# A change to a kernel

A Trainium2 kernel in raw Bass. Each change is traced through the code before it is run; then its result is given, and at the end why.

## The inputs

From the reference program:

~~~python
D_MODEL = 1024
BATCH = 1
SEQ = 512
DEPTH = 2
ROPE_THETA = 10000.0
NORM_EPS = 1e-6
BRANCH_W = D_MODEL // 2
N_BRANCH = 3
GLA_HEADS = 4
GLA_DV = BRANCH_W // GLA_HEADS
GLA_DK = GLA_DV // 2
GLA_RANK = 16
GLA_TAU = 16.0
GLA_CHUNK = 64
GLA_QK_W = GLA_HEADS * GLA_DK
DIFF_HEADS = 4
DIFF_D = BRANCH_W // (2 * DIFF_HEADS)
DIFF_QK_W = DIFF_HEADS * 2 * DIFF_D
DIFF_QBLOCK = 128
DIL_HEADS = 8
DIL_HD = BRANCH_W // DIL_HEADS
DIL_W = DIL_HEADS * DIL_HD
DIL_PATTERNS = ((128, 1), (512, 4), (2048, 16))
DIL_QBLOCK = 64
IN_SPLITS = (
    GLA_QK_W, GLA_QK_W, BRANCH_W, BRANCH_W, GLA_RANK, GLA_RANK,
    DIFF_QK_W, DIFF_QK_W, BRANCH_W, BRANCH_W,
    DIL_W, DIL_W, BRANCH_W, BRANCH_W,
    N_BRANCH * D_MODEL,
)
IN_COLS = sum(IN_SPLITS)
kernel_name = "hybrid_gla_diff_dilated_encoder"
_drawn_inputs = setup_inputs
def setup_inputs(seed: int = 0) -> dict:
    key = jax.random.key(seed)
    ks = jax.random.split(key, 12)
    nrm = jax.random.normal
    return {
        "x": nrm(ks[0], (BATCH, SEQ, D_MODEL), jnp.float32),
        "norm_g": 1.0 + 0.02 * nrm(ks[1], (DEPTH, D_MODEL), jnp.float32),
        "w_in": nrm(ks[2], (DEPTH, D_MODEL, IN_COLS), jnp.float32) * D_MODEL ** -0.5,
        "gla_gate_up": nrm(ks[3], (DEPTH, 2, GLA_RANK, GLA_QK_W), jnp.float32) * GLA_RANK ** -0.5,
        "gla_gate_b": 0.02 * nrm(ks[4], (DEPTH, 2, GLA_QK_W), jnp.float32),
        "gla_norm_g": 1.0 + 0.02 * nrm(ks[5], (DEPTH, GLA_DV), jnp.float32),
        "diff_lambda": 0.1 * nrm(ks[6], (DEPTH, 4, DIFF_D), jnp.float32),
        "diff_norm_g": 1.0 + 0.02 * nrm(ks[7], (DEPTH, 2 * DIFF_D), jnp.float32),
        "w_branch": nrm(ks[8], (DEPTH, N_BRANCH, BRANCH_W, D_MODEL), jnp.float32) * BRANCH_W ** -0.5,
        "w_out": nrm(ks[9], (DEPTH, D_MODEL, D_MODEL), jnp.float32) * D_MODEL ** -0.5,
        "final_norm_g": 1.0 + 0.02 * nrm(ks[10], (D_MODEL,), jnp.float32),
    }
def setup_inputs(seed=0):
    import zlib
    import numpy as np
    out = dict(_drawn_inputs(seed))
    spreads = {}
    factors = {'gla_gate_b': 8.0, 'gla_norm_g': 6.054, 'diff_norm_g': 8.0, 'final_norm_g': 2.918}
    for name, (base, spread) in spreads.items():
        noise = np.random.default_rng([zlib.crc32(name.encode()), seed]).standard_normal(out[name].shape)
        drawn = base * np.exp(spread * noise) if base else spread * noise
        out[name] = __import__('jax').numpy.asarray(drawn.astype(out[name].dtype))
    for name, factor in factors.items():
        out[name] = (out[name] * factor).astype(out[name].dtype)
    return out
~~~

## The kernel

This version passes the check below. Parts that the changes do not touch are left out, as marked.

~~~python
import math
from contextlib import ExitStack
import numpy as np
import concourse.bass as bass
from concourse import mybir
F32 = mybir.dt.float32
F32R = mybir.dt.float32r
U32 = mybir.dt.uint32
ACT = mybir.ActivationFunctionType
ALU = mybir.AluOpType
AX_X = mybir.AxisListType.X
P = 128
DEPTH, S, D = 2, 512, 1024
KT = D // P
QB = S // P
NG = 4
DK, DV = 64, 128
RANK = 16
CH = 64
NC = S // CH
HD = 64
THETA, EPS = 10000.0, 1e-6
PATTERNS = ((128, 1), (512, 4), (2048, 16))
TAU = 16.0
TILES = ["v0", "v1", "v2", "v3", "a", "bq", "bk", "cq", "ck", "ag", "bg", "cg", "m0", "m1", "m2", "m3", "m4", "m5"]
NT = len(TILES)
T = {name: n for n, name in enumerate(TILES)}
UNIT_TILES = TILES[4:]
GU = 3 + len(UNIT_TILES)
ROWS_LAYER = 1 + NG * GU + 12 + 8
BRANCH_ROW, OUT_ROW = 1 + NG * GU, 1 + NG * GU + 12
RAW = 3
LOADS_FIRST = [len([n for n in range(4) if (n + 1) % RAW == s]) for s in range(RAW)]
LOADS_GROUP = [len(range(s, GU, RAW)) for s in range(RAW)]
LOADS_LAYER = [LOADS_FIRST[s] + NG * LOADS_GROUP[s] + len([c for c in range(3, 20) if (c + 2) % RAW == s]) for s in range(RAW)]
assert sum(LOADS_LAYER) == ROWS_LAYER
SLOT = [1, 2, 0, 3, 0, 1, 2, 3, 0, 1, 2, 3, 0, 1, 2, 0, 3]
VALUES = ["bv", "cv", "av"]
assert len(SLOT) == GU and (GU - 3) % RAW == 2
SPLIT = 4
OUT_SLOT = [3, 1, 2, 0]
BRANCH_SLOTS = 3
LAYER_TILES = 1 + NG * NT + 24 + 8
BRANCH_TILE, OUT_TILE = 1 + NG * NT, 1 + NG * NT + 24
FILLERS = ["cg", "m0", "m1", "m2", "m3", "m4", "m5"]
BY_DVE = ["ag", "bg", "cg"]
BY_ACT = [n for n in TILES if n not in BY_DVE]
C_GA, C_GD, C_DL, C_LI, NPAR = 0, 1, 2, 258, 260
class Signal:
    def __init__(self, sem, per, credit=0):
        self.sem, self.per, self.credit = sem, per, credit
    def at(self, n, k):
        return self.sem, n * self.per + (self.credit + k)
class Chain:
    def __init__(self, eng, steps, n):
        self.eng, self.steps, self.n, self.k = eng, steps, n, 0
    def did(self, ins):
        ins.then_inc(self.steps.sem, 1)
        self.k += 1
        return self.k
    def need(self, k):
        self.eng.wait_ge(*self.steps.at(self.n, k))
    def last(self):
        self.need(self.k)
    def close(self):
        assert self.k == self.steps.per, (self.k, self.steps.per)
def arrival(n):
    if n < 4:
        return (n + 1) % RAW, 0, n // RAW + 1
    if n < 4 + GU:
        s = (n - 4) % RAW
        return s, LOADS_GROUP[s], LOADS_FIRST[s] + (n - 4) // RAW + 1
    c = n - BRANCH_ROW
    s = (c + 2) % RAW
    return s, 0, LOADS_FIRST[s] + NG * LOADS_GROUP[s] + c // RAW
def sq_slot(e):
    return 0 if e == 0 else 1 + (e - 1) % 5
def freed_by(u):
    return 4 if u < 3 else T[UNIT_TILES[u - 3]] + 1
def q_of(n, head):
    return 6 * n + head
def high_of(n, head):
    return 6 * n + 2 + head
def low_of(n, head):
    return 6 * n + 4 + head
def unit_of(j):
    return j // 2 if j < 8 else j - 4
def build(nc, x_d, w_d, par_d, up_d, gain_d, cos_d, sin_d, lmask_d, cmask_d, gmask_d, ident_d, out_d, gate_d, xkeep_d):
    with ExitStack() as ctx:
        def sb(name, shape, dt=F32):
            return ctx.enter_context(nc.sbuf_tensor(name, shape, dt))
        def bank(name):
            return ctx.enter_context(nc.psum_tensor(name, [P, S], F32))
        def sig(name, per, credit=0):
            return Signal(ctx.enter_context(nc.semaphore(name)), per, credit)
# ... lines 96 to 100 left out
        hh = sb("hh", [P, KT, S], F32R)
        hl = sb("hl", [P, KT, S], F32R)
        y = sb("y", [P, 3 * NG, S])
        raw_w = sb("raw_w", [P, RAW, 8, P])
        wh = sb("wh", [P, SPLIT, 8, P], F32R)
        wl = sb("wl", [P, SPLIT, 8, P], F32R)
# ... lines 107 to 109 left out
        with nc.sbuf_tensor("group", [P, 3 * NG, S], F32) as group:
# ... lines 111 to 119 left out
        rx, attsum = rr[:, 0, :], rr[:, 1, :]
# ... lines 121 to 129 left out
        six = sb("six", [P, 6, S])
# ... lines 131 to 144 left out
        mean = sb("mean", [P, P], F32R)
        cst = sb("cst", [P, 2])
        gain = sb("gain", [P, (DEPTH + 1) * KT])
        rcol = sb("rcol", [P, QB])
        proj = [bank("proj0"), bank("proj1")]
        score = [bank("score0"), bank("score1")]
        turn = [bank("turn0"), bank("turn1")]
        obank, mbank = bank("obank"), bank("mbank")
# ... lines 153 to 161 left out
        tile_done = sig("tile_done", LAYER_TILES, LAYER_TILES)
        xsum_done = sig("xsum_done", 1)
# ... lines 164 to 173 left out
        xsq_done = sig("xsq_done", KT)
        xr_done = sig("xr_done", 1)
        rx_ready = sig("rx_ready", 1)
        act_pre = sig("act_pre", 1)
        xg_done = sig("xg_done", 3)
# ... lines 179 to 200 left out
        xacc_done = sig("xacc_done", KT - 2, 2 - KT)
# ... lines 202 to 210 left out
        w_ready = sig("w_ready", 12)
        y_read = sig("y_read", 3, 1)
        sq_low_done = sig("sq_low_done", 2)
        s_mean = sig("s_mean", 0)
        dve_grp = sig("dve_grp", 35)
        ab_normed = sig("ab_normed", 1)
        yl_ready = sig("yl_ready", 3 * NG)
        z_read = sig("z_read", 24, 6)
        mixed = sig("mixed", 8, 2)
        dve_mix = sig("dve_mix", 24)
        x_ready = sig("x_ready", 8, 8)
        out_ready = sig("out_ready", 5)
        split_done = sig("split_done", ROWS_LAYER, RAW)
        yh_ab = sig("yh_ab", 2 * NG)
        c_rotated = sig("c_rotated", 1)
        c_parts = sig("c_parts", 1)
        pool_grp = sig("pool_grp", 3)
        out_pool = sig("out_pool", 3)
        pool_high = sig("pool_high", ROWS_LAYER)
        swapped = sig("swapped", 2 * 64)
        gstored = [sig(f"gstored{s}", 3 * 16, 16) for s in range(2)]
        x_kept = sig("x_kept", 16)
        x_back = sig("x_back", 16)
        gloaded = [sig(f"gloaded{s}", 4 * 16) for s in range(2)]
        s_out = sig("s_out", 16)
        block = ctx.enter_context(nc.Block())
        def free_of(name, L, i):
            if name in BY_DVE:
                return dve_free.at(L, len(BY_DVE) * i + (BY_DVE.index(name) + 1))
            return act_free.at(L, len(BY_ACT) * i + (BY_ACT.index(name) + 1))
        def high_of_y(L, k):
            return yh_ab.at(L, k + 1) if k < 2 * NG else yh_c.at(L, k - 2 * NG + 1)
        tbanks = score + [obank]
        def uh(k):
            return yh[:, k, :]
        def ul(k):
            return yh[:, KT + k, :] if k < 4 else yl[:, (3, 4, 5, 9)[k - 4], :]
        def gain_of(n, k):
            return gain[:, n * KT + k:n * KT + k + 1]
        def rows_of(head):
            return slice(HD * head, HD * head + HD)
        def low_parts(eng, t, n, head):
            own, other = rows_of(head), rows_of(1 - head)
            return eng.tensor_tensor(yh[other, q_of(n, head):low_of(n, head) + 1:4, :], t[own, 0:2, :],
                                     yh[own, q_of(n, head):high_of(n, head) + 1:2, :].bitcast(F32), ALU.subtract)
        def apart(eng):
            eng.sem_inc(s_passed.sem, 1)
        @block.sync
        def _(sp):
            for n in range(4):
                t = slice(2 * n, 2 * n + 2)
                sp.dma_start(x[:, t, :], x_d[:, t, :]).then_inc(s_x[n].sem, 16)
            def unit(L, row, slot):
                sp.dma_start(raw_w[:, slot, :, :], w_d[L * ROWS_LAYER + row, :, :].rearrange(
                    "p (t c) -> p t c", c=P)).then_inc(loaded[slot].sem, 16)
            for L in range(DEPTH):
                sp.wait_ge(*y_read.at(L * NG, 0))
                sp.dma_start(par[:, :], par_d[L, :, :]).then_inc(s_par.sem, 16)
                for n in range(RAW if L == 0 else 0, RAW + 1):
                    sp.wait_ge(*split_done.at(L, n + 1 - RAW))
                    unit(L, n, arrival(n)[0])
                if L:
                    sp.wait_ge(*x_ready.at(L, 0))
                    sp.dma_start(xkeep_d, x[:, :, :]).then_inc(x_kept.sem, 16)
                with sp.Fori(0, NG) as i:
                    sp.wait_ge(*soft_ready.at(L * NG + i, 0))
                    sp.dma_start(up[:, :], up_d[L * NG + i, :, :]).then_inc(s_up.sem, 16)
                    for j in range(GU):
                        last = 4 + j - RAW if j >= RAW else 4 + max(n for n in range(GU) if n % RAW == j) - GU
                        sp.wait_ge(*split_done.at(L, i * GU + (last + 1)))
                        unit(L, i * GU + (4 + j), arrival(4 + j)[0])
                for row in range(BRANCH_ROW + RAW, ROWS_LAYER):
                    sp.wait_ge(*split_done.at(L, row - RAW + 1))
                    unit(L, row, arrival(row)[0])
                    if row == BRANCH_ROW + 8:
                        sp.wait_ge(*tile_done.at(L, BRANCH_TILE + 1))
                        if L:
                            sp.wait_ge(*x_kept.at(0, 16))
                        sp.dma_start(x[:, :, :], xkeep_d if L else x_d).then_inc(x_back.sem, 16)
            for k in (3, 0, 4, 5, 1, 6, 7, 2):
                if k >= 3:
                    sp.wait_ge(*out_ready.at(0, k - 2))
                else:
                    sp.wait_ge(*out_pool.at(0, k + 1))
                sp.dma_start(out_d[:, k, :], y[:, k, :]).then_inc(s_out.sem, 16)
            sp.wait_ge(*s_out.at(0, 16 * KT))
        @block.gpsimd
        def _(pool):
            pool.sem_inc(split_done.sem, RAW)
            def split_high(L, i, n, slot, free):
                s, per_group, count = arrival(n)
                src = raw_w[:, s, :, :]
                pool.wait_ge(*loaded[s].at(L, 16 * (i * per_group + count)))
                pool.wait_ge(*tile_done.at(L, free))
                apart(pool)
                pool.tensor_scalar(wh[:, slot, :, :], src, 1.0, 1.0, ALU.mult, ALU.mult).then_inc(pool_high.sem, 1)
            def split_low(L, i, n, slot):
                src = raw_w[:, arrival(n)[0], :, :]
                pool.wait_ge(*pool_high.at(L, i * GU + (n + 1)))
                apart(pool)
                for k in range(0, KT, KT // 2):
                    half = slice(k, k + KT // 2)
                    ins = pool.tensor_tensor(wl[:, slot, half, :], src[:, half, :], wh[:, slot, half, :].bitcast(F32), ALU.subtract)
                ins.then_inc(split_done.sem, 1)
            def split(L, i, n, slot, free):
                split_high(L, i, n, slot, free)
                split_low(L, i, n, slot)
            for L in range(DEPTH):
                pool.wait_ge(*loaded[arrival(0)[0]].at(L, 16 * arrival(0)[2]))
                pool.wait_ge(*tile_done.at(L, OUT_TILE + 5 - LAYER_TILES))
                apart(pool)
                pool.tensor_scalar(wh[:, OUT_SLOT[0], :, :], raw_w[:, arrival(0)[0], :, :], 1.0, 1.0, ALU.mult, ALU.mult).then_inc(pool_high.sem, 1)
                pool.wait_ge(*pool_high.at(L, 1))
                apart(pool)
                rest_cols = slice(2 * RANK, 4 * RANK)
                pool.tensor_tensor(wh[:, OUT_SLOT[0], :, rest_cols], raw_w[:, arrival(0)[0], :, rest_cols],
                                   wh[:, OUT_SLOT[0], :, rest_cols].bitcast(F32), ALU.subtract).then_inc(split_done.sem, 1)
                if L == 0:
                    for n in range(1, 4):
# ... lines 330 to 336 left out
                def tiles(i):
                    G = L * NG + i
                    grp = Chain(pool, pool_grp, G)
                    for u in range(4, GU):
                        if u == 3 + UNIT_TILES.index("m1"):
# ... lines 342 to 346 left out
                            apart(pool)
                            pool.tensor_tensor(raw[:, :, :], raw[:, :, :], rot[:, :, :], ALU.add).then_inc(c_rotated.sem, 1)
                        if u == 3 + UNIT_TILES.index("m2"):
                            pool.wait_ge(*qk_high.at(G, 4))
                            pool.wait_ge(*split_done.at(L, i * GU + (u + 1)))
                            apart(pool)
                            grp.did(low_parts(pool, raw, 1, 0))
# ... lines 354 to 367 left out
                tiles(NG - 1)
                for c in range(12):
                    if c == BRANCH_SLOTS:
                        pool.wait_ge(*ab_normed.at((L + 1) * NG, 0))
                        apart(pool)
                        for k in range(2 * NG):
                            pool.tensor_scalar(yh[:, k, :], y[:, k, :], 1.0, 1.0, ALU.mult, ALU.mult).then_inc(yh_ab.sem, 1)
                    last = (NG - 1) * NT + 1 + freed_by(GU - 4 + c) if c < BRANCH_SLOTS else BRANCH_TILE + 2 * (c - BRANCH_SLOTS + 1)
                    split(L, 0, BRANCH_ROW + c, SLOT[c % BRANCH_SLOTS], last)
                for o in range(8):
                    last = BRANCH_TILE if o == 0 else BRANCH_TILE + 2 * (9 + o) if o < SPLIT else OUT_TILE + o - SPLIT + 1
                    split(L, 0, OUT_ROW + o, OUT_SLOT[o % SPLIT], last)
            for k in range(3):
                pool.wait_ge(*rx_ready.at(DEPTH, 1))
                pool.wait_ge(*xg_done.at(0, k + 1))
                apart(pool)
                pool.tensor_tensor(y[:, k, :], x[:, k, :], rx, ALU.mult).then_inc(out_pool.sem, 1)
        @block.scalar
        def _(act):
            act.sem_inc(act_free.sem, 2)
            act.sem_inc(wt_ready.sem, 1)
            act.sem_inc(soft_ready.sem, 1)
            for s in range(2):
                act.sem_inc(gstored[s].sem, 16)
            act.dma_start(gain[:, :], gain_d).then_inc(s_gain.sem, 16)
            for n in range(RAW):
                slot = arrival(n)[0]
                act.dma_start(raw_w[:, slot, :, :], w_d[n, :, :].rearrange("p (t c) -> p t c", c=P)).then_inc(loaded[slot].sem, 16)
            act.wait_ge(*s_init.at(0, 1))
            def high_unscaled(n, e):
                act.wait_ge(*x_ready.at(n - 1, e + 1))
                act.activation(uh(e), x[:, e, :], ACT.Copy, scale=gain_of(n, e)).then_inc(uh_ready.sem, 1)
            def square_of_x(n, e):
                act.wait_ge(*x_ready.at(n - 1, e + 1))
                if e >= 6:
                    act.wait_ge(*(xacc_done.at(n, e - 5) if n else xpart_done.at(0, e - 4)))
                act.activation(six[:, sq_slot(e), :], x[:, e, :], ACT.Square).then_inc(xsq_done.sem, 1)
            def rsqrt_of_x(n):
                act.wait_ge(*(xsum_done.at(n - 1, 1) if n else xpart_done.at(0, KT)))
                act.activation(rx, mbank[:, :], ACT.Ln, bias=cst[:, 0:1], scale=P / D).then_inc(act_pre.sem, 1)
                act.wait_ge(*act_pre.at(n, 1))
                act.activation(mbank[:, :], rx, ACT.Exp, scale=-0.5).then_inc(xr_done.sem, 1)
                act.activation(rx, rx, ACT.Exp, scale=-0.5).then_inc(rx_ready.sem, 1)
            for e in range(KT):
                act.wait_ge(*s_x[e // 2].at(0, 16))
# ... lines 413 to 419 left out
            for L in range(DEPTH):
                rsqrt_of_x(L)
                def high_scaled(*tiles):
                    for k in tiles:
                        act.wait_ge(*t_ready.at(L, k + 1))
                        act.activation(hh[:, k, :], tbanks[k % 3][:, :], ACT.Copy).then_inc(hh_ready.sem, 1)
                high_scaled(0, 1, 2, 3, 4, 5)
                def load_gates(d):
                    for s in range(2):
                        act.wait_ge(*gstored[s].at((L + 1) * NG, 0))
                    act.dma_start(gates[:, d % 2, :, :], gate_d[3 * d:3 * d + 3, :, :].rearrange(
                        "g p s -> p g s")).then_inc(gloaded[d % 2].sem, 16)
                def group(i, first):
                    G = L * NG + i
                    grp = Chain(act, act_grp, G)
                    def have(name):
                        act.wait_ge(*tile_done.at(L, i * NT + (T[name] + 2)))
                    def free(ins):
                        return ins.then_inc(act_free.sem, 1)
                    def values_out(b):
                        have(f"v{b}")
                        free(act.activation(v[:, b, :], proj[b % 2][:, 0:3 * P], ACT.Copy, scale=rcol[:, b:b + 1] if first else 1.0))
# ... lines 442 to 459 left out
                    def unrotated(m, name):
                        have(name)
                        free(act.activation((raw_b if name[0] == "b" else raw)[:, m, :], proj[T[name] % 2][:, :], ACT.Copy, scale=(HD ** -0.5, 1.0)[m]))
                    def decays():
                        act.wait_ge(*cum_ready.at(G, 1))
                        act.activation(qhat, cum, ACT.Exp, scale=1 / TAU).then_inc(decay_done.sem, 1)
                        act.activation(rest, rest, ACT.Exp, scale=1 / TAU).then_inc(decay_done.sem, 1)
                        act.activation(decay[:, :], total[:, :], ACT.Exp, scale=1 / TAU).then_inc(decay_done.sem, 1)
                        act.wait_ge(*decay_done.at(G, 1))
                        act.activation(cum, cum, ACT.Exp, scale=-1 / TAU).then_inc(decay_done.sem, 1)
                    def gla_rows():
                        have("a")
                        up_rows, low_rows = slice(0, DK), slice(DK, P)
                        for m, src in enumerate((up_rows, low_rows)):
                            for dst in (up_rows, low_rows):
                                ins = act.activation(raw[dst, m, :], proj[T["a"] % 2][src, :], ACT.Copy, scale=(DK ** -0.5, 1.0)[m])
                        free(ins)
# ... lines 477 to 489 left out
                    def high_parts(n):
                        act.wait_ge(*(b_rotated, c_rotated)[n].at(G, 1))
                        t = (w, raw)[n]
                        for head in range(2):
                            own = rows_of(head)
                            act.activation(yh[own, q_of(n, head):high_of(n, head) + 1:2, :], t[own, 0:2, :], ACT.Copy).then_inc(qk_high.sem, 1)
                    def copy_rows(n, tile, head, src):
                        other = rows_of(1 - src)
                        act.dma_start(yh[other, tile(n, head), :].bitcast(F32), yh[rows_of(src), tile(n, head), :].bitcast(F32)).then_inc(copied[n].sem, 16)
                    def copy_high(n):
                        act.wait_ge(*qk_high.at(G, 2 * n + 2))
                        for head in range(2):
                            copy_rows(n, high_of, head, head)
                    def copy_low(n):
                        act.wait_ge(*(b_parts, c_parts)[n].at(G, 1))
                        for head in range(2):
                            copy_rows(n, low_of, head, 1 - head)
                    def swap_halves(key):
                        act.wait_ge(*free_of(key, L, i))
                        src, dst = (raw_b, rot_b) if key[0] == "b" else (raw, rot)
                        for a in range(4):
                            b = a ^ 1
                            act.dma_start(dst[32 * a:32 * a + 32, :, :], src[32 * b:32 * b + 32, :, :]).then_inc(swapped.sem, 16)
# ... lines 513 to 525 left out
                    def tanh_gate(k, name):
                        have(name)
                        act.activation(sg[:, k, :], proj[T[name] % 2][:, :], ACT.Tanh, scale=0.5).then_inc(tanh_done.sem, 1)
                    def merge_gate(m):
                        have(f"m{m}")
                        act.wait_ge(*gstored[m % 2].at(G, 16 * (m // 2)))
                        free(act.activation(gstage[:, m % 2, :], proj[T[f"m{m}"] % 2][:, :], ACT.Tanh, scale=0.5))
                        act.wait_ge(*free_of(f"m{m}", L, i))
                        act.dma_start(gate_d[i * 6 + m, :, :], gstage[:, m % 2, :]).then_inc(gstored[m % 2].sem, 16)
                    def exp(j):
                        act.wait_ge(*max_ready.at(G, j + 1))
                        if j >= 4:
                            act.wait_ge(*w_ready.at(G, unit_of(j - 4) + 1))
                        src, k = (score[j % 2][:, :], 1.0) if j < 8 else (sneg[:, j % 2, :], -1.0)
                        act.activation(probs[:, j % 4, :], src, ACT.Exp, bias=negmax[:, j:j + 1], scale=k,
                                       accum_out=sums[:, j:j + 1]).then_inc(exp_done.sem, 1)
                    def turned(u):
                        act.wait_ge(*turn_done.at(G, u + 1))
                        if u == 4:
                            act.wait_ge(*out_done.at(G, 3))
                        q = (u if u < 4 else (u - 4) // 2) * P
                        act.activation((wt if u < 4 or u % 2 == 0 else wt1)[:, :, q:q + P], turn[u % 2][:, :].rearrange("p (k q) -> p k q", k=QB),
                                       ACT.Copy).then_inc(wt_ready.sem, 1)
# ... lines 549 to 568 left out
                    act.wait_ge(*out_done.at(G, 3))
                    act.activation(sqb[:, :], obank[:, :], ACT.Square).then_inc(sq_done.sem, 1)
                    act.wait_ge(*out_done.at(G, 2))
                    act.activation(sq_high, obank[:, :], ACT.Square).then_inc(sq_high_done.sem, 1)
                    for u in range(4, 10):
                        exp(u + 6)
                        turned(u)
                        if u == 5:
# ... lines 577 to 581 left out
                            grp.last()
                            act.activation(rr[:, :, :], rr[:, :, :], ACT.Exp, scale=-0.5).then_inc(r_done.sem, 1)
                        if u == 7:
                            merge_gate(3)
# ... lines 586 to 592 left out
                with act.Fori(1, NG) as i:
                    group(i, False)
                act.wait_ge(*y_read.at((L + 1) * NG, 0))
                load_gates(0)
                load_gates(1)
                for k in range(2 * NG, 3 * NG):
                    act.activation(yh[:, k, :], y[:, k, :], ACT.Copy).then_inc(yh_c.sem, 1)
                for d in range(2, KT):
                    act.wait_ge(*mixed.at(L, d - 1))
                    load_gates(d)
                for s in range(2):
                    act.wait_ge(*gloaded[s].at(L + 1, 0))
                for e in range(KT):
                    square_of_x(L + 1, e)
                    if L + 1 < DEPTH:
                        high_unscaled(L + 1, e)
                    elif e < 3:
                        act.wait_ge(*xsq_done.at(DEPTH, e + 1))
                        act.activation(x[:, e, :], x[:, e, :], ACT.Copy, scale=gain_of(DEPTH, e)).then_inc(xg_done.sem, 1)
            rsqrt_of_x(DEPTH)
        @block.vector
        def _(dve):
            dve.sem_inc(y_read.sem, 1)
            dve.sem_inc(z_read.sem, 6)
            dve.sem_inc(x_ready.sem, 8)
            dve.sem_inc(mixed.sem, 2)
            for t, val in ((att[:, 0, 0:P], 1 / P), (cst[:, 0:1], EPS), (cst[:, 1:2], 1.0),
                           (state[:, :, :], 0.0)):
                last = dve.memset(t, val)
            last.then_inc(s_init.sem, 1)
            dve.wait_ge(*s_init.at(0, 1))
            dve.tensor_copy(mean[:, :], att[:, 0, 0:P]).then_inc(s_mean.sem, 1)
            dve.wait_ge(*s_mean.at(0, 1))
            dve.memset(att[:, :, :], 0.0).then_inc(s_mean.sem, 1)
            dve.wait_ge(*s_mean.at(0, 2))
            def add_square(n, e):
                dve.wait_ge(*xsq_done.at(n, e + 1))
                if e >= 2:
                    dve.wait_ge(*xacc_done.at(n, e - 1))
                dve.tensor_tensor(six[:, 0, :], six[:, 0, :], six[:, sq_slot(e), :], ALU.add).then_inc(xacc_done.sem, 1)
            def low_unscaled(n, e):
                dve.wait_ge(*uh_ready.at(n, e + 1))
                dve.scalar_tensor_tensor(ul(e), x[:, e, :], gain_of(n, e), uh(e).bitcast(F32), ALU.mult, ALU.subtract).then_inc(ul_ready.sem, 1)
            for e in range(KT):
                low_unscaled(0, e)
            def normed(n, k, dst):
                return dve.scalar_tensor_tensor(dst, x[:, k, :], gain_of(n, k), mbank[:, :], ALU.mult, ALU.mult)
            for L in range(DEPTH):
                chain = Chain(dve, dve_pre, L)
                dve.wait_ge(*xr_done.at(L, 1))
                def low_part(k):
                    dve.wait_ge(*hh_ready.at(L, k + 1))
                    dve.tensor_tensor(hl[:, k, :], tbanks[k % 3][:, :], hh[:, k, :].bitcast(F32), ALU.subtract).then_inc(hl_ready.sem, 1)
                for k in range(KT):
                    if k >= 3:
                        dve.wait_ge(*hl_ready.at(L, k - 2))
                    normed(L, k, tbanks[k % 3][:, :]).then_inc(t_ready.sem, 1)
                    if k:
                        low_part(k - 1)
                low_part(KT - 1)
                dve.wait_ge(*tile_done.at(L, 1))
                dve.wait_ge(*rx_ready.at(L, 1))
                dve.tensor_tensor(low[:, :], turn[1][0:4 * RANK, :], rx[0:4 * RANK, :], ALU.mult).then_inc(low_ready.sem, 1)
                dve.wait_ge(*s_const.at(1, 0))
                apart(dve)
                def lambda_sums():
                    dve.wait_ge(*s_par.at(L, 16))
                    dl = par[:, C_DL:C_DL + 4 * HD].rearrange("p (n d) -> p n d", n=4)
                    apart(dve)
                    chain.did(dve.tensor_tensor_reduce(junk[:, :], dl[:, 0, :], dl[:, 1, :], 1.0, 0.0, ALU.mult, ALU.add, sc[:, 0:1]))
                    chain.last()
                    apart(dve)
                    chain.did(dve.tensor_tensor_reduce(junk[:, :], dl[:, 2, :], dl[:, 3, :], 1.0, 0.0, ALU.mult, ALU.add, sc[:, 1:2]))
                def lambda_scales():
                    dve.wait_ge(*lam_exp.at(L, 1))
                    chain.did(dve.tensor_tensor(sc[:, 2:3], sc[:, 1:2], sc[:, 0:1], ALU.subtract))
                    chain.last()
                    chain.did(dve.tensor_tensor(sc[:, 2:3], sc[:, 2:3], par[:, C_LI:C_LI + 1], ALU.subtract))
                    chain.did(dve.tensor_scalar(sc[:, 3:4], par[:, C_GA:C_GA + 1], 0.5, None, ALU.mult))
                    chain.did(dve.tensor_scalar(sc[:, 4:5], par[:, C_GD:C_GD + 1], par[:, C_LI + 1:C_LI + 2], 0.5, ALU.mult, ALU.mult))
                    chain.last()
                    chain.close()
                    apart(dve)
                def group(i, first):
                    G = L * NG + i
                    grp = Chain(dve, dve_grp, G)
                    dve.wait_ge(*wt_ready.at(G, 0))
                    def have(name):
                        dve.wait_ge(*tile_done.at(L, i * NT + (T[name] + 2)))
                    def free(ins):
                        return ins.then_inc(dve_free.sem, 1)
# ... lines 684 to 716 left out
                    def silu(k, name):
                        dve.wait_ge(*tanh_done.at(G, k + 1))
                        free(dve.scalar_tensor_tensor(sg[:, k, :], sg[:, k, :], 1.0, proj[T[name] % 2][:, :], ALU.add, ALU.mult))
# ... lines 720 to 729 left out
                    def row_max(j):
                        dve.wait_ge(*score_done.at(G, j + 1))
                        if j < 8:
                            dve.tensor_reduce(negmax[:, j:j + 1], score[j % 2][:, :], AX_X, ALU.max, negate=True).then_inc(max_ready.sem, 1)
                        else:
                            b = (j - 8) // 2
                            if j >= 10:
                                dve.wait_ge(*exp_done.at(G, j - 1))
                            apart(dve)
                            dve.tensor_tensor_reduce(sneg[:, j % 2, :], score[j % 2][:, :], lmask[:, S - P - P * b:2 * S - P - P * b], -1.0, 3.0e38,
                                                     ALU.add, ALU.min, negmax[:, j:j + 1]).then_inc(max_ready.sem, 1)
# ... lines 741 to 745 left out
                    def update(n):
                        return (mbank if n % 2 else turn[1])[:, (n // 2) * DV:(n // 2 + 1) * DV]
# ... lines 748 to 805 left out
                    dve.wait_ge(*out_done.at(G, 5))
                    dve.scalar_tensor_tensor(y[:, 2 * NG + i, :], mbank[:, :], 0.5, sg[:, 2, :], ALU.mult, ALU.mult).then_inc(y_read.sem, 1)
                    dve.wait_ge(*y_read.at(G, 3))
                    grp.close()
# ... lines 810 to 816 left out
                for d in range(KT):
                    dve.wait_ge(*gloaded[d % 2].at(L, 16 * (d // 2 + 1)))
                    for g in range(3):
                        zt = 3 * d + g
                        dve.wait_ge(*tile_done.at(L, BRANCH_TILE + zt + 1))
                        if g == 0 and d:
                            dve.wait_ge(*mixed.at(L, d))
                        dst = za[:, 0, :] if g == 0 else za[:, 1, :]
                        if g == 2:
                            mix.last()
                        dve.scalar_tensor_tensor(dst, gates[:, d % 2, g, :], 1.0, zbanks[zt % 6][:, :], ALU.add, ALU.mult).then_inc(z_read.sem, 1)
                        if g == 1:
                            dve.wait_ge(*z_read.at(L, zt + 1))
                            mix.did(dve.tensor_tensor(za[:, 0, :], za[:, 0, :], za[:, 1, :], ALU.add))
                    dve.wait_ge(*z_read.at(L, 3 * d + 3))
                    mix.did(dve.tensor_tensor(hh[:, d, :], za[:, 0, :], za[:, 1, :], ALU.add))
                    mix.did(dve.tensor_tensor(za[:, 0, :], za[:, 0, :], za[:, 1, :], ALU.add))
                    mix.last()
                    dve.tensor_tensor(hl[:, d, :], za[:, 0, :], hh[:, d, :].bitcast(F32), ALU.subtract).then_inc(mixed.sem, 1)
                mix.close()
                dve.wait_ge(*x_back.at(L, 16))
                for e in range(KT):
                    dve.wait_ge(*tile_done.at(L, OUT_TILE + e + 1))
                    dve.scalar_tensor_tensor(x[:, e, :], proj[e % 2][:, :], 0.5, x[:, e, :], ALU.mult, ALU.add).then_inc(x_ready.sem, 1)
                    if L + 1 < DEPTH:
                        low_unscaled(L + 1, e)
                    if 1 <= e < KT - 1:
                        add_square(L + 1, e)
                dve.wait_ge(*x_ready.at(L + 1, 0))
                apart(dve)
            dve.wait_ge(*xr_done.at(DEPTH, 1))
            for k in range(3, KT):
                normed(DEPTH, k, y[:, k, :]).then_inc(out_ready.sem, 1)
        @block.tensor
        def _(pe):
            pe.sem_inc(tile_done.sem, LAYER_TILES)
            pe.wait_ge(*s_mean.at(0, 1))
            def x_mean_rest(n):
                pe.wait_ge(*xacc_done.at(n, KT - 2))
                pe.matmul(mbank[:, :], mean[:, :].bitcast(F32), six[:, sq_slot(0), :], start=True, stop=False)
            def x_mean_last(n):
                pe.wait_ge(*xsq_done.at(n, KT))
                pe.matmul(mbank[:, :], mean[:, :].bitcast(F32), six[:, sq_slot(KT - 1), :], start=False, stop=True).then_inc(xsum_done.sem, 1)
            def x_mean_part(k):
                pe.wait_ge(*xsq_done.at(0, k + 1))
                last = pe.matmul(mbank[:, :], mean[:, :].bitcast(F32), six[:, sq_slot(k), :], start=(k == 0), stop=(k == KT - 1))
                last.then_inc(xpart_done.sem, 1)
                return last
            def product(dst, slot, ks):
                for k in ks:
                    for a, b in ((wh, hh), (wh, hl), (wl, hh)):
                        last = pe.matmul(dst, a[:, slot, k, :], b[:, k, :], start=(k == 0 and a is wh and b is hh),
                                         stop=(k == KT - 1 and a is wl))
                return last
            for L in range(DEPTH):
                def low_rank(ks):
                    for k in ks:
                        pe.wait_ge(*uh_ready.at(L, k + 1))
                        pe.matmul(turn[1][:, :], wh[:, OUT_SLOT[0], k, :], uh(k), start=(k == 0), stop=False)
                        pe.wait_ge(*ul_ready.at(L, k + 1))
                        last = pe.matmul(turn[1][:, :], wh[:, OUT_SLOT[0], k, :], ul(k), start=False, stop=(k == KT - 1))
                    return last
                def first_values():
                    def part(b, k, x_part, w_part, start, stop):
                        return pe.matmul(proj[b][:, 0:3 * P], x_part[:, P * b:P * b + P], w_part[:, 0:3, k, :], start=start, stop=stop)
# ... lines 882 to 887 left out
                    for b in range(2):
                        for k in range(KT):
                            pe.wait_ge(*ul_ready.at(L, k + 1))
                            part(b, k, ul(k), wh, False, False)
                    low_rank(range(4 if L else 0, KT)).then_inc(tile_done.sem, 1)
                    pe.wait_ge(*s_const.at(1, 0))
                    pe.wait_ge(*rx_ready.at(L, 1))
# ... lines 895 to 912 left out
                def group(i, first):
                    G = L * NG + i
                    def arrived(u):
                        pe.wait_ge(*split_done.at(L, i * GU + (u + 2)))
                    def bank_free(t):
                        if t >= 2:
                            pe.wait_ge(*free_of(TILES[t - 2], L, i))
                        else:
                            pe.wait_ge(*act_free.at(L, len(BY_ACT) * i + (t - 1)))
                    def project(name, ks=range(KT)):
                        t, u = T[name], 3 + UNIT_TILES.index(name)
                        if 0 in ks:
                            arrived(u)
                            bank_free(t)
                        last = product(proj[t % 2][:, :], SLOT[u], ks)
                        if KT - 1 in ks:
                            last.then_inc(tile_done.sem, 1)
                    filled = 0
                    def fill(steps):
                        nonlocal filled
                        while steps:
                            tile, k = divmod(filled, KT)
                            n = min(steps, KT - k)
                            project(FILLERS[tile], range(k, k + n))
                            filled, steps = filled + n, steps - n
                    def x_high(k):
                        return uh(k) if first else hh[:, k, :]
                    def x_low(k):
                        return ul(k) if first else hl[:, k, :]
                    def gate():
                        pe.wait_ge(*s_up.at(G, 16))
                        pe.matmul(turn[0][:, :], up[0:4 * RANK, 0:P], low[:, :], start=True, stop=True).then_inc(gate_done.sem, 1)
# ... lines 945 to 997 left out
                    def turn_weights(u):
                        pe.wait_ge(*w_ready.at(G, u + 1))
                        if u >= 2:
                            pe.wait_ge(*wt_ready.at(G, u - 1))
                        for k in range(QB):
                            last = pe.transpose(turn[u % 2][:, P * k:P * k + P], w[:, u % 2, P * k:P * k + P], ident[:, :])
                        last.then_inc(turn_done.sem, 1)
                    def values(ready, done, *products):
                        pe.wait_ge(*wt_ready.at(G, ready))
                        for k in range(QB):
                            for dst, cols, weights in products:
                                last = pe.matmul(dst, v[:, k, cols], weights[:, k, :], start=(k == 0), stop=(k == QB - 1))
                        last.then_inc(done.sem, 1)
                    def mean_of(dst, n):
                        pe.wait_ge(*sq_low_done.at(G, n))
                        pe.matmul(dst[:, :], mean[:, :], sq_high, start=True, stop=False)
                        pe.matmul(dst[:, :], mean[:, :], sq_low, start=False, stop=True).then_inc(out_done.sem, 1)
# ... lines 1015 to 1054 left out
                with pe.Fori(0, 2) as half:
                    for c in range(6):
                        pe.wait_ge(*split_done.at(L, half * 6 + (BRANCH_ROW + c + 1)))
                        for is_low in range(2):
                            for zt in (2 * c, 2 * c + 1):
# ... lines 1060 to 1066 left out
                                        last = pe.matmul(zbanks[zt % 6][:, :], a[:, SLOT[c % BRANCH_SLOTS], n, :], (yl if is_low else yh)[:, b, :],
                                                         start=(k == 0 and a is wh and not is_low), stop=(k == NG - 1 and is_low == 1))
                                if is_low:
                                    last.then_inc(tile_done.sem, 1)
                pe.wait_ge(*act_free.at(L + 1, 0))
                for e in range(2):
                    pe.wait_ge(*split_done.at(L, OUT_ROW + e + 1))
                    for k in range(KT - 1):
                        if e == 0:
                            pe.wait_ge(*mixed.at(L, k + 1))
                        product(proj[e][:, :], OUT_SLOT[e % SPLIT], [k])
                pe.wait_ge(*mixed.at(L, KT))
                for e in range(KT):
                    if e >= 2:
                        pe.wait_ge(*split_done.at(L, OUT_ROW + e + 1))
                        pe.wait_ge(*x_ready.at(L, e - 1))
                    product(proj[e % 2][:, :], OUT_SLOT[e % SPLIT], range(KT) if e >= 2 else [KT - 1]).then_inc(tile_done.sem, 1)
            x_mean_rest(DEPTH)
            x_mean_last(DEPTH)
def tables():
    half = HD // 2
    inv = (1.0 / THETA ** (np.arange(0, HD, 2, dtype=np.float32) / HD)).astype(np.float32)
    ang = np.arange(S, dtype=np.float32)[:, None] * inv[None, :]
    lane = np.arange(P) % half
    sign = np.where(np.arange(P) % HD < half, -1.0, 1.0).astype(np.float32)
    cos = np.cos(ang)[:, lane].T
    sin = np.sin(ang)[:, lane].T * sign[:, None]
    ahead = np.arange(P)[:, None] + (S - P) - np.arange(2 * S - P)[None, :]
    count = np.zeros(ahead.shape, np.int64)
    for window, dil in PATTERNS:
        count += (ahead % dil == 0) & (np.abs(ahead) // dil <= window // (2 * dil))
    logs = np.where(count > 0, np.log(np.maximum(count, 1)), -1e30).astype(np.float32)
    t = np.arange(S) % CH
    cmask = np.ones((P, S), np.float32)
    cmask[:DK, t == 0] = 0
    cmask[DK:, t == CH - 1] = 0
    a, b = np.arange(P)[:, None], np.arange(P)[None, :]
    same = a // CH == b // CH
    gmask = np.stack([same & (a <= b), same & (a >= b)], 1).astype(np.uint32)
    return [np.ascontiguousarray(t) for t in (cos.astype(np.float32), sin.astype(np.float32), logs, cmask, gmask,
                                              np.eye(P, dtype=np.float32))]
def columns():
    names = ["aq", "ak", "av", "ag", "lf", "lb", "bq", "bk", "bv", "bg", "cq", "ck", "cv", "cg", "m"]
    widths = [256, 256, 512, 512, 16, 16] + [512] * 8 + [3072]
    starts = np.cumsum([0] + widths[:-1])
    return dict(zip(names, starts.tolist()))
def stream(w_in, w_branch, w_out):
    at = columns()
# ... lines 1115 to 1129 left out
        for u, cols in enumerate(order[GU * i:GU * i + GU]):
# ... lines 1131 to 1138 left out
def decay_projections(gate_up, gate_b):
    out = np.zeros((DEPTH, NG, P, P + 1), np.float32)
    for hd in range(NG):
        for d in range(2):
            c = DK * d
            for half in range(2):
                r = 2 * RANK * half + RANK * d
                out[:, hd, r:r + RANK, c:c + DK] = gate_up[:, d, :, DK * hd:DK * hd + DK]
            out[:, hd, c:c + DK, P] = gate_b[:, d, DK * hd:DK * hd + DK]
    return out.reshape(DEPTH * NG, P, P + 1)
def parameters(gla_g, diff_lambda, diff_g):
    out = np.zeros((DEPTH, P, NPAR), np.float32)
    out[:, :, C_GA] = gla_g
    out[:, :, C_GD] = diff_g
    out[:, :, C_DL:C_DL + 4 * HD] = diff_lambda.reshape(DEPTH, 1, -1)
    for layer in range(DEPTH):
        init = 0.8 - 0.6 * math.exp(-0.3 * layer)
        out[layer, :, C_LI] = init
        out[layer, :, C_LI + 1] = 1.0 - init
    return out
def kernel(x, norm_g, w_in, gla_gate_up, gla_gate_b, gla_norm_g, diff_lambda, diff_norm_g, w_branch, w_out, final_norm_g):
# ... lines 1160 to 1174 left out
    args = [nc.dram_tensor(n, a.shape, mybir.dt.from_np(a.dtype), kind="ExternalInput").ap() for n, a in arrays.items()]
    out = nc.dram_tensor("out_t", (P, KT, S), F32, kind="ExternalOutput").ap()
    gate_scratch = nc.dram_tensor("gate_scratch", (3 * KT, P, S), F32, kind="Internal").ap()
    x_scratch = nc.dram_tensor("x_scratch", (P, KT, S), F32, kind="Internal").ap()
# ... lines 1179 to 1182 left out
~~~

## The check

Each version is built for the chip and then run in the instruction-level simulator with its race detector on. The run must end, and the outputs must be finite and agree with the reference within bounds. A version can fail by a data race, a semaphore race, a deadlock, NaN or inf, wrong values, a read of memory that it has not written, or a refusal by the build. The simulator fills memory that was never written with NaN and refuses most reads of bytes that still belong to an earlier tile.

## Change 1, to the kernel above

~~~diff
--- before.py
+++ after.py
@@ -220,6 +220,8 @@
         dve_mix = sig("dve_mix", 24)
         x_ready = sig("x_ready", 8, 8)
         out_ready = sig("out_ready", 5)
+        std_done = sig("std_done", 1)
+        inv_done = sig("inv_done", 1)
         split_done = sig("split_done", ROWS_LAYER, RAW)
         yh_ab = sig("yh_ab", 2 * NG)
         c_rotated = sig("c_rotated", 1)
@@ -241,6 +243,8 @@
         def high_of_y(L, k):
             return yh_ab.at(L, k + 1) if k < 2 * NG else yh_c.at(L, k - 2 * NG + 1)
         tbanks = score + [obank]
+        halves = [slice(0, S // 2), slice(S // 2, S)]
+        last_out, last_mean = [proj[1], score[0]], [mbank, turn[0]]
         def uh(k):
             return yh[:, k, :]
         def ul(k):
@@ -287,13 +291,14 @@
                         if L:
                             sp.wait_ge(*x_kept.at(0, 16))
                         sp.dma_start(x[:, :, :], xkeep_d if L else x_d).then_inc(x_back.sem, 16)
-            for k in (3, 0, 4, 5, 1, 6, 7, 2):
-                if k >= 3:
-                    sp.wait_ge(*out_ready.at(0, k - 2))
-                else:
-                    sp.wait_ge(*out_pool.at(0, k + 1))
-                sp.dma_start(out_d[:, k, :], y[:, k, :]).then_inc(s_out.sem, 16)
-            sp.wait_ge(*s_out.at(0, 16 * KT))
+            for h, cols in enumerate(halves):
+                for k, n in ((3, 2), (0, 2), (5, 2), (7, 1), (2, 1)):
+                    if k >= 3:
+                        sp.wait_ge(*out_ready.at(h, k + n - 3))
+                    else:
+                        sp.wait_ge(*out_pool.at(h, k + n))
+                    sp.dma_start(out_d[:, k:k + n, cols], y[:, k:k + n, cols]).then_inc(s_out.sem, 16)
+            sp.wait_ge(*s_out.at(0, 16 * 10))
         @block.gpsimd
         def _(pool):
             pool.sem_inc(split_done.sem, RAW)
@@ -377,11 +382,12 @@
                 for o in range(8):
                     last = BRANCH_TILE if o == 0 else BRANCH_TILE + 2 * (9 + o) if o < SPLIT else OUT_TILE + o - SPLIT + 1
                     split(L, 0, OUT_ROW + o, OUT_SLOT[o % SPLIT], last)
-            for k in range(3):
-                pool.wait_ge(*rx_ready.at(DEPTH, 1))
-                pool.wait_ge(*xg_done.at(0, k + 1))
-                apart(pool)
-                pool.tensor_tensor(y[:, k, :], x[:, k, :], rx, ALU.mult).then_inc(out_pool.sem, 1)
+            for h, cols in enumerate(halves):
+                for k in range(3):
+                    pool.wait_ge(*inv_done.at(h, 1))
+                    pool.wait_ge(*xg_done.at(0, k + 1))
+                    apart(pool)
+                    pool.tensor_tensor(y[:, k, cols], x[:, k, cols], rx[:, cols], ALU.mult).then_inc(out_pool.sem, 1)
         @block.scalar
         def _(act):
             act.sem_inc(act_free.sem, 2)
@@ -602,14 +608,21 @@
                     load_gates(d)
                 for s in range(2):
                     act.wait_ge(*gloaded[s].at(L + 1, 0))
-                for e in range(KT):
+                for e in range(KT if L + 1 < DEPTH else KT - 1):
                     square_of_x(L + 1, e)
                     if L + 1 < DEPTH:
                         high_unscaled(L + 1, e)
                     elif e < 3:
                         act.wait_ge(*xsq_done.at(DEPTH, e + 1))
                         act.activation(x[:, e, :], x[:, e, :], ACT.Copy, scale=gain_of(DEPTH, e)).then_inc(xg_done.sem, 1)
-            rsqrt_of_x(DEPTH)
+            act.wait_ge(*xacc_done.at(DEPTH, KT - 6))
+            for h, cols in enumerate(halves):
+                act.wait_ge(*x_ready.at(DEPTH - 1, KT + h))
+                act.activation(six[:, sq_slot(KT - 1), cols], x[:, KT - 1, cols], ACT.Square).then_inc(xsq_done.sem, 1)
+                act.wait_ge(*xsum_done.at(DEPTH - 1 + h, 1))
+                act.activation(last_mean[h][:, cols], last_mean[h][:, cols], ACT.Sqrt, bias=cst[:, 0:1], scale=P / D).then_inc(std_done.sem, 1)
+                act.wait_ge(*inv_done.at(h, 1))
+                act.activation(last_mean[h][:, cols], rx[:, cols], ACT.Copy).then_inc(rx_ready.sem, 1)
         @block.vector
         def _(dve):
             dve.sem_inc(y_read.sem, 1)
@@ -835,18 +848,36 @@
                     dve.tensor_tensor(hl[:, d, :], za[:, 0, :], hh[:, d, :].bitcast(F32), ALU.subtract).then_inc(mixed.sem, 1)
                 mix.close()
                 dve.wait_ge(*x_back.at(L, 16))
-                for e in range(KT):
+                for e in range(KT if L + 1 < DEPTH else KT - 1):
                     dve.wait_ge(*tile_done.at(L, OUT_TILE + e + 1))
                     dve.scalar_tensor_tensor(x[:, e, :], proj[e % 2][:, :], 0.5, x[:, e, :], ALU.mult, ALU.add).then_inc(x_ready.sem, 1)
                     if L + 1 < DEPTH:
                         low_unscaled(L + 1, e)
                     if 1 <= e < KT - 1:
                         add_square(L + 1, e)
-                dve.wait_ge(*x_ready.at(L + 1, 0))
-                apart(dve)
-            dve.wait_ge(*xr_done.at(DEPTH, 1))
-            for k in range(3, KT):
-                normed(DEPTH, k, y[:, k, :]).then_inc(out_ready.sem, 1)
+                if L + 1 < DEPTH:
+                    dve.wait_ge(*x_ready.at(L + 1, 0))
+                    apart(dve)
+            def last_update(h):
+                dve.wait_ge(*tile_done.at(DEPTH - 1, OUT_TILE + KT + h))
+                dve.scalar_tensor_tensor(x[:, KT - 1, halves[h]], last_out[h][:, halves[h]], 0.5, x[:, KT - 1, halves[h]],
+                                         ALU.mult, ALU.add).then_inc(x_ready.sem, 1)
+            def last_inverse(h):
+                dve.wait_ge(*std_done.at(h, 1))
+                dve.reciprocal(rx[:, halves[h]], last_mean[h][:, halves[h]]).then_inc(inv_done.sem, 1)
+            def last_normed(h, *tiles):
+                dve.wait_ge(*rx_ready.at(DEPTH + h, 1))
+                dve.wait_ge(*x_ready.at(DEPTH - 1, KT + h))
+                for k in tiles:
+                    dve.scalar_tensor_tensor(y[:, k, halves[h]], x[:, k, halves[h]], gain_of(DEPTH, k), last_mean[h][:, halves[h]],
+                                             ALU.mult, ALU.mult).then_inc(out_ready.sem, 1)
+            last_update(0)
+            last_inverse(0)
+            last_update(1)
+            last_normed(0, 3, 4, 5)
+            last_inverse(1)
+            last_normed(0, 6, 7)
+            last_normed(1, 3, 4, 5, 6, 7)
         @block.tensor
         def _(pe):
             pe.sem_inc(tile_done.sem, LAYER_TILES)
@@ -1076,13 +1107,32 @@
                             pe.wait_ge(*mixed.at(L, k + 1))
                         product(proj[e][:, :], OUT_SLOT[e % SPLIT], [k])
                 pe.wait_ge(*mixed.at(L, KT))
-                for e in range(KT):
+                for e in range(KT if L + 1 < DEPTH else KT - 1):
                     if e >= 2:
                         pe.wait_ge(*split_done.at(L, OUT_ROW + e + 1))
                         pe.wait_ge(*x_ready.at(L, e - 1))
                     product(proj[e % 2][:, :], OUT_SLOT[e % SPLIT], range(KT) if e >= 2 else [KT - 1]).then_inc(tile_done.sem, 1)
-            x_mean_rest(DEPTH)
-            x_mean_last(DEPTH)
+            def last_product(h, ks):
+                for k in ks:
+                    for a, b in ((wh, hh), (wh, hl), (wl, hh)):
+                        last = pe.matmul(last_out[h][:, halves[h]], a[:, OUT_SLOT[(KT - 1) % SPLIT], k, :], b[:, k, halves[h]],
+                                         start=(k == 0 and a is wh and b is hh), stop=(k == KT - 1 and a is wl))
+                return last
+            def last_square_sum(h, slot, first):
+                return pe.matmul(last_mean[h][:, halves[h]], mean[:, :].bitcast(F32), six[:, slot, halves[h]], start=first, stop=not first)
+            pe.wait_ge(*split_done.at(DEPTH - 1, OUT_ROW + KT))
+            pe.wait_ge(*x_ready.at(DEPTH - 1, KT - 2))
+            last_product(0, range(KT)).then_inc(tile_done.sem, 1)
+            last_product(1, range(KT // 4))
+            pe.wait_ge(*xacc_done.at(DEPTH, KT - 2))
+            for h in range(2):
+                last_square_sum(h, sq_slot(0), True)
+            last_product(1, range(KT // 4, KT // 2))
+            pe.wait_ge(*xsq_done.at(DEPTH, KT))
+            last_square_sum(0, sq_slot(KT - 1), False).then_inc(xsum_done.sem, 1)
+            last_product(1, range(KT // 2, KT)).then_inc(tile_done.sem, 1)
+            pe.wait_ge(*xsq_done.at(DEPTH, KT + 1))
+            last_square_sum(1, sq_slot(KT - 1), False).then_inc(xsum_done.sem, 1)
 def tables():
     half = HD // 2
     inv = (1.0 / THETA ** (np.arange(0, HD, 2, dtype=np.float32) / HD)).astype(np.float32)
~~~

### Trace

1. The diff in order.
   - Signals: `std_done` and `inv_done`, both per 1.
   - Names: `halves` = columns 0:256 and 256:512; `last_out` = proj[1], score[0]; `last_mean` = mbank, turn[0].
   - SP: ten half-width stores of `y`, with a final wait of 160 on `s_out`.
   - Pool: tiles 0..2 per half, gated by `inv_done` instead of `rx_ready`.
   - ACT: the last layer's squares stop at e=6. Then per half come Square, Sqrt in place in PSUM, and a Copy of `rx` back to PSUM.
   - DVE: the last update loop stops at e=6. The new functions are `last_update`, `last_inverse` and `last_normed`. The final `xr_done` wait and the last-layer `x_ready.at(L + 1, 0)` with `apart` go.
   - PE: the last-layer loop stops at e=6. The eighth output tile is split by columns into two banks, and the square sums into two banks.

2. Does `tile_done` still count correctly? LAYER_TILES = 1+72+24+8 = 105 and OUT_TILE = 97. At L=1 the loop gives e=0..6, positions 98..104. `last_product(0, ...)` gives 105 and `last_product(1, ...)` gives 106. DVE waits `OUT_TILE + KT + h` = 105, then 106. Only PE increments this semaphore. No printed wait uses layer index 2, so the extra count harms nothing.

3. `x_ready` has per 8, credit 8. Before layer 1 it is 16; e=0..6 brings 23, `last_update(0)` 24, `last_update(1)` 25. ACT waits `x_ready.at(1, 8+h)` = 24, 25, and `last_normed` waits the same values. PE waits `KT - 2` = 22, the update of e=5, which was the last reader of proj[1]. That equals the old e=7 wait (`e - 1` = 6).

4. `xsq_done`, per 8: 16 before the last round, seven squares reach 23, the halves give 24 and 25. PE waits `xsq_done.at(2, 8)` = 24 and `at(2, 9)` = 25.
   `xacc_done`, per 6, credit -6: six additions for n=1 and six for n=2 end at 12. `at(2, 6)` = 12-6+6 = 12, so slot 0 holds e=0..6.
   Can the square of e=7 overwrite a live slot? `sq_slot(7)` = 1+6%5 = 2, last held by e=2. That is consumed by the second addition, and ACT waits `xacc_done.at(DEPTH, 2)`. Closed. DVE's `add_square(2, 6)` needs 23, supplied by ACT's e=6.

5. `xsum_done`, per 1: the old final wait was `at(1, 1)` = 2, so layer 1 leaves 1. The new waits are 2 and 3, met by the two final square sums. `rx_ready` stands at 2 after two `rsqrt_of_x` calls, and `last_normed` waits 3 and 4. `std_done` and `inv_done` go 1, 2. Each of these has one incrementing engine.

6. Is there a cycle? PE issues product 0 (tile 105), a quarter of product 1, waits 12 on `xacc_done` (already due from the loop), writes both first square sums, does another quarter, then waits 24 on `xsq_done`.
   DVE does `last_update(0)` after 105, ACT squares half 0, PE ends sum 0, and ACT takes Sqrt and signals `std_done` 1. DVE's `last_inverse(0)` then signals `inv_done` 1, and ACT copies to mbank with `rx_ready` 3.
   DVE next waits 106. PE's remaining `last_product(1, range(KT // 2, KT))` has no wait before it, so this arrives. Then x_ready 25, ACT square, PE sum 1, Sqrt, `std_done` 2.
   Meanwhile DVE's `last_normed(0, 3, 4, 5)` needs only `rx_ready` 3 and `x_ready` 24, and `last_inverse(1)` follows. ACT does not wait for output tiles. No cycle.

7. PSUM banks. Product 0 writes proj[1]; afterwards only DVE reads it, while PE writes score[0], mbank and turn[0].
   mbank: both PE writes precede `xsum_done` 2, then Sqrt, reciprocal, Copy and DVE reads chain through `std_done`, `inv_done` and `rx_ready`. PE's later writes go to score[0] and turn[0].
   turn[0] has the same chain ending at 4. While ACT works on turn[0], DVE reads mbank or score[0]. The Trainium skill on PSUM makes a collision depend on one bank and quadrant being shared, and no pair here shares a bank.

8. Could score[0], mbank or turn[0] still carry branch sums? The definition of `zbanks` is left out. PE has passed `mixed.at(L, KT)`; DVE issues that last increment after every `z_read` of the layer, with `z_read` waits before the final additions. Group-phase readers are behind the branch work. Closed whichever six banks these are.

9. Accumulation. `last_product` starts only at k=0 of wh·hh, and stops at k=7 of wl. For h=1 the pieces 0..1, 2..3 and 4..7 all go to score[0] and cover each k once. The interleaved square sums use mbank and turn[0]. The Trainium skill says a `first_mm` matmul clears bits over the whole bank but not beyond it, so none of the four open groups clears another. The unused half of each bank is never read: every reader slices `halves[h]`.

10. Stationary data: slot `OUT_SLOT[7 % 4]` = 0+2 of the list? Correction: OUT_SLOT = [3, 1, 2, 0], so index 3 gives slot 0. Pool's `split` for o=7 uses the same entry, and PE waits `OUT_ROW + KT`, its eighth row.

11. Values: mean is 1/P, scaled by P/D, plus EPS, Sqrt, then reciprocal: the same quantity as Exp(-0.5·Ln). The Trainium skill prescribes VectorE reciprocal with Sqrt in place of Rsqrt and measures small Sqrt error. Operand legality: fp32 writes to PSUM by ACT are allowed, DVE takes one PSUM tensor input each time, and Pool touches only SBUF.

12. `rx` is now written by DVE. Half 0 is complete at `inv_done` 1 and half 1 at 2. Pool waits `inv_done.at(h, 1)` and reads `rx[:, cols]`; ACT waits the same. Old ACT uses of `rx` precede `std_done` in ACT's FIFO. The allocation of `rr` is left out, so possible aliases are not judged.

13. `x`: `last_update(1)` writes tile 7 columns 256:512 while ACT may square, and PE works from, columns 0:256 only. The bytes are disjoint. ACT scales x tiles 0..2 in place after their squares; Pool waits `xg_done`, and DVE's final tiles are 3..7. DVE's own x writes are covered by waits 24/25 before `last_normed`, which replaces the removed 24 wait.

14. Stores: DVE's order is half 0 tiles 3..7 (counts 1..5), then half 1 (6..10). SP waits 2, 4, 5 and 7, 9, 10 for pairs (3,4), (5,6), (7). Pool counts 2, 3 and 5, 6 cover (0,1) and (2). Ten stores cover all eight tiles in both halves, and 16·10 = 160 is waited in full. Pool's and ACT's old reads of `y` precede PE's branch matmuls through `yh_ab` and `yh_c`, and DVE's reads for `yl` precede the low ones through `yl_ready`.

15. The removed `apart(dve)` touches only `s_passed`, on which no printed line waits. The new DVE instructions have at most two waits ahead, as does the retained `x_back` plus `tile_done` update. Pool keeps its `apart`.

16. No fault stands. The riskiest access is DVE reading mbank in `last_normed(0, ...)` after ACT rewrote it, closed by `dve.wait_ge(*rx_ready.at(DEPTH + h, 1))`. The early PE write of score[0] is closed by `pe.wait_ge(*mixed.at(L, KT))`. The remaining doubt lies in aliases in left-out lines; the forecast is that the version passes.

Verdict before the run: it passes the check (chance of passing: 87 in 100).

### Result

The version passed the check. It also gave the right result on a Trainium2 chip.

## Why change 1 passed

A near version failed with a data race:

~~~text
PsumBankConflict: PSUM bank conflict (core 0): DVE READ(mbank) and the earlier Activation READ(mbank) both use PSUM bank 7, partitions 0-31, and nothing orders them: the earlier instruction is Activation instruction #825 and engine DVE is only synchronized with Activation instructions through #824.
Prior Instruction I-3138 : ACT Activation wait:S[inv_done]>=1 out=[dt.float32@group_set+5120:[[6144, 128], [1, 256]]] in=[dt.float32@mbank_set:[[512, 128], [1, 256]], 0, 1, 0] func=ActivationFunctionType.Copy  update:S[rx_ready]++1
[cut]
~~~

From that version to this one:

~~~diff
--- before.py
+++ after.py
@@ -385,5 +385,5 @@
             for h, cols in enumerate(halves):
                 for k in range(3):
-                    pool.wait_ge(*rx_ready.at(DEPTH + h, 1))
+                    pool.wait_ge(*inv_done.at(h, 1))
                     pool.wait_ge(*xg_done.at(0, k + 1))
                     apart(pool)
@@ -623,5 +623,5 @@
                 act.activation(last_mean[h][:, cols], last_mean[h][:, cols], ACT.Sqrt, bias=cst[:, 0:1], scale=P / D).then_inc(std_done.sem, 1)
                 act.wait_ge(*inv_done.at(h, 1))
-                act.activation(rx[:, cols], last_mean[h][:, cols], ACT.Copy).then_inc(rx_ready.sem, 1)
+                act.activation(last_mean[h][:, cols], rx[:, cols], ACT.Copy).then_inc(rx_ready.sem, 1)
         @block.vector
         def _(dve):
@@ -865,7 +865,7 @@
             def last_inverse(h):
                 dve.wait_ge(*std_done.at(h, 1))
-                dve.reciprocal(last_mean[h][:, halves[h]], last_mean[h][:, halves[h]]).then_inc(inv_done.sem, 1)
+                dve.reciprocal(rx[:, halves[h]], last_mean[h][:, halves[h]]).then_inc(inv_done.sem, 1)
             def last_normed(h, *tiles):
-                dve.wait_ge(*inv_done.at(h, 1))
+                dve.wait_ge(*rx_ready.at(DEPTH + h, 1))
                 dve.wait_ge(*x_ready.at(DEPTH - 1, KT + h))
                 for k in tiles:
@@ -874,8 +874,8 @@
             last_update(0)
             last_inverse(0)
-            last_normed(0, 3)
             last_update(1)
-            last_normed(0, 4, 5, 6, 7)
+            last_normed(0, 3, 4, 5)
             last_inverse(1)
+            last_normed(0, 6, 7)
             last_normed(1, 3, 4, 5, 6, 7)
         @block.tensor
~~~

The place most easily broken is the hand-over of mbank from ACT to DVE. In the passing version `last_inverse` reads mbank and writes `rx`. ACT then waits `inv_done` and writes mbank with `act.activation(last_mean[h][:, cols], rx[:, cols], ACT.Copy)`. `last_normed` reads mbank only after `dve.wait_ge(*rx_ready.at(DEPTH + h, 1))`, which that same Copy raises to 3 and then 4. Each use of mbank by one engine therefore ends before the other's begins.

In the near version the Copy ran the other way: ACT I-3138 waited `inv_done` >= 1 and read mbank into `rx`. DVE's `last_normed` waited only `inv_done` and `x_ready`, both of which DVE itself increments, so it was not ordered after that Copy. The message names both reads, bank 7 and partitions 0-31, with DVE synchronized only through Activation instruction #824 while the Copy is #825.

The rule is bank by quadrant, reads against reads included. The message shows the checker applying it, and the Trainium skill's page on PSUM states it for ScalarE and VectorE reads on the chip. The near version on a chip: not run.

The second half follows the same chain in turn[0]. `last_normed(0, 6, 7)` may overlap ACT's Copy into turn[0], but it reads mbank, another bank.

The trace in hindsight. The forecast was right. Step 7 decided it, with step 16 naming the `rx_ready` wait that the near version lacked.

Step 7 is false in "DVE reads mbank or score[0]": ACT touches turn[0] only after `xsum_done` 3, which needs `x_ready` 25, raised by the update that reads score[0]. That read is over, and only mbank remains. Step 9 is false in "none of the four open groups": the proj[1] product closed before the others began, so at most three are open, in score[0], mbank and turn[0]. Step 13 is false in "while ACT may square, and PE works from, columns 0:256 only": `last_update(1)` follows `last_inverse(0)`, whose `std_done` 1 comes after ACT's Square of half 0, and PE never reads `x`. None of these changes the conclusion.

Step 8 argued without the left-out definition of `zbanks`, and step 12 left aliases of `rr` open. The pass settles both for the checker. The separate chip run gave the right result.

To carry over. When a PSUM bank is handed between ScalarE and VectorE, check that the later engine is ordered after the other engine's last access to that bank, a read included, and not only after the increment that made the data ready.
